# A change to a kernel

A Trainium2 kernel in raw Bass. Each change is traced through the code before it is run; then its result is given, and at the end why.

## The inputs

From the reference program:

~~~python
D_MODEL = 2048
BATCH = 1
SEQ = 256
DEPTH = 1
PLE_DIM = 256
D_FF = 5632
EPS = 1e-6
MLA_HEADS = 8
QK_NOPE = 128
QK_ROPE = 64
QK_HEAD = QK_NOPE + QK_ROPE
V_HEAD = 128
Q_LORA = 512
KV_LORA = 256
ROPE_BASE = 10000.0
Q_BLOCK = 128
MLA_OUT = MLA_HEADS * V_HEAD
MLA_IN = Q_LORA + KV_LORA + QK_ROPE
RWKV_HEAD = 64
RWKV_HEADS = 16
RWKV_DIM = RWKV_HEADS * RWKV_HEAD
DECAY_LORA = 64
AAA_LORA = 64
GATE_LORA = 128
GN_EPS = 64e-5
RWKV_IN = 3 * RWKV_DIM + DECAY_LORA + AAA_LORA + GATE_LORA
D_MIX = MLA_OUT + RWKV_DIM
D_IN = MLA_IN + RWKV_IN
kernel_name = "hymba_mla_rwkv7_macaron_ple"
~~~

The reference program's inputs, by name, type and shape:

~~~text
x: float32 [1, 256, 2048]
p: float32 [1, 1, 256, 256]
norm_ffn1: float32 [1, 2048]
w1_gate: float32 [1, 2048, 5632]
w1_up: float32 [1, 2048, 5632]
w1_down: float32 [1, 5632, 2048]
norm_mix: float32 [1, 2048]
w_in: float32 [1, 2048, 4160]
q_a_norm: float32 [1, 512]
w_q_b: float32 [1, 512, 1536]
kv_a_norm: float32 [1, 256]
w_kv_b: float32 [1, 256, 2048]
q_norm: float32 [1, 192]
k_norm: float32 [1, 192]
mu_shift: float32 [1, 3328]
w0: float32 [1, 1024]
w_w2: float32 [1, 64, 1024]
a0: float32 [1, 1024]
w_a2: float32 [1, 64, 1024]
w_g2: float32 [1, 128, 1024]
k_k: float32 [1, 1024]
k_a: float32 [1, 1024]
r_k: float32 [1, 16, 64]
ln_x_w: float32 [1, 1024]
ln_x_b: float32 [1, 1024]
w_out: float32 [1, 2048, 2048]
norm_ffn2: float32 [1, 2048]
w2_gate: float32 [1, 2048, 5632]
w2_up: float32 [1, 2048, 5632]
w2_down: float32 [1, 5632, 2048]
norm_ple: float32 [1, 2048]
w_ple_gate: float32 [1, 2048, 2048]
w_ple_proj: float32 [1, 256, 2048]
~~~

## The kernel

This version passes the check below. Parts that the changes do not touch are left out, as marked.

~~~python
from contextlib import ExitStack
import numpy as np
import concourse.bass as bass
from concourse import mybir
F32 = mybir.dt.float32
F32R = mybir.dt.float32r
U32 = mybir.dt.uint32
ALU = mybir.AluOpType
ACT = mybir.ActivationFunctionType
X_AXIS = mybir.AxisListType.X
P = 128
SEQ, D, FF, PLE = 256, 2048, 5632, 256
TT = SEQ // P
# ... lines 14 to 19 left out
RH, RN = 16, 64
# ... lines 21 to 25 left out
CHUNK = 64
NCHUNK = SEQ // CHUNK
# ... lines 28 to 53 left out
def constant_table():
    s, t = np.arange(P)[:, None], np.arange(P)[None, :]
    same = (s // CHUNK) == (t // CHUNK)
    cs, ct = s % CHUNK, np.arange(CHUNK)[None, :]
    rate = -np.exp(-0.5)
    parts = {
        "ident": s == t,
        "cum_in": rate * (same & (s <= t)),
        "cum_ex": rate * (same & (s < t)),
        "cum_all": rate * ((s // CHUNK) == np.arange(2)[None, :]),
# ... lines 64 to 70 stand in the diff
    }
    freq = (1.0 / (10000.0 ** (np.arange(0, ROPE, 2, dtype=np.float32) / np.float32(ROPE)))).astype(np.float32)
    ang = np.arange(SEQ, dtype=np.float32)[:, None] * freq[None, :]
    for name, f in (("cos", np.cos), ("sin", np.sin)):
        parts[name] = f(ang).astype(np.float32).reshape(TT, P, HALF).transpose(1, 0, 2).reshape(P, TT * HALF)
    for l in LEVELS:
        odd = np.array([c for c in range(CHUNK) if (c // l) % 2])
        even = np.array([c for c in range(CHUNK) if not (c // l) % 2])
# ... lines 79 to 84 left out
def hybrid_layer(nc, table, w, out):
    where = constant_table()[1]
    ctx = ExitStack()
    with ctx:
# ... lines 89 to 95 left out
        def sb(name, shape, dt=F32, at=None):
            if at is None:
                at = base[0]
                base[0] += -(-size(shape) // 64) * 64
                assert base[0] <= limit, (name, base[0] - limit)
            return nc.alloc_sbuf_tensor_at(name, shape, dt, offset=at)
# ... lines 102 to 119 left out
        def const(name):
            a, n = where[name]
            return con[:, a:a + n]
# ... lines 123 to 168 left out
        B_ = sb("B_", [P, TT, 256])
        Kd = sb("Kd", [P, TT, 256])
        R_ = sb("R_", [P, TT, 256])
        vv = sb("vv", [P, TT, 256])
# ... lines 173 to 175 left out
        ART = sb("ART", [P, 2, TT, 2, P])
        BT = sb("BT", [P, 2, SEQ])
        KT = sb("KT", [P, 2, SEQ])
        X = sb("X", [P, 8, CHUNK], at=HT)
        Q = sb("Q", [P, 8, CHUNK], at=HT + 4096)
# ... lines 181 to 197 stand in the diff
        base[0] = WHI0
        zz = sb("zz", [P, TT, 3, 256])
        pv3 = sb("pv3", [P, TT, 3, 256])
        gc = sb("gc", [P, 6, 256])
# ... lines 202 to 212 left out
        PS = ctx.enter_context(nc.psum_tensor("PS", [P, 8, COLS], F32))
        ident = const("ident")
        def sem(name):
            return ctx.enter_context(nc.semaphore(name))
        gain_loaded, ident_loaded, gains_loaded, con_loaded = map(
            sem, ("gain_loaded", "ident_loaded", "gains_loaded", "con_loaded"))
        x_loaded = [sem(f"x_loaded{q}") for q in range(4)]
        first_hi_ready, first_lo_ready, table_loaded = map(sem, ("first_hi_ready", "first_lo_ready", "table_loaded"))
        raw_loaded = [sem(f"raw_loaded{k}") for k in range(RAW)]
        hi_ready, lo_ready, block_used = map(sem, ("hi_ready", "lo_ready", "block_used"))
        gains_turned, banks_read = sem("gains_turned"), sem("banks_read")
        xT_turned, xT_hi_ready, xT_ready = map(sem, ("xT_turned", "xT_hi_ready", "xT_ready"))
        squares, var_ready, rstd_ready = sem("squares"), sem("var_ready"), sem("rstd_ready")
        qk_var, qk_rstd = sem("qk_var"), sem("qk_rstd")
        silu_ready, h_ready, h_turned, hT_hi_ready, hT_ready = map(
            sem, ("silu_ready", "h_ready", "h_turned", "hT_hi_ready", "hT_ready"))
        vec, pool_chain, zero_row = sem("vec"), sem("pool_chain"), sem("zero_row")
        z_evac, lora_stored, zero_stored = sem("z_evac"), sem("lora_stored"), sem("zero_stored")
        z_stored = [sem(f"z_stored{k}") for k in range(2)]
        lora_loaded, gqk_loaded = sem("lora_loaded"), sem("gqk_loaded")
        lora_mixed, lora_curved, lora_turned, lora_ready = map(sem, ("lora_mixed", "lora_curved", "lora_turned", "lora_ready"))
        lat_squares, lat_turned, lat_hi, lat_ready = map(sem, ("lat_squares", "lat_turned", "lat_hi", "lat_ready"))
        q_evac, kv_evac, q_squares, q_summed, k_squares = map(sem, ("q_evac", "kv_evac", "q_squares", "q_summed", "k_squares"))
        qkn_ready, v4_ready, qk_turned, qT_ready, kT_ready = map(sem, ("qkn_ready", "v4_ready", "qk_turned", "qT_ready", "kT_ready"))
        scored, neg_max, exps, probs_ready, probs_turned, kn_ready = map(
            sem, ("scored", "neg_max", "exps", "probs_ready", "probs_turned", "kn_ready"))
        PT_a, PT_v, attended, head_hi, heads_out = map(sem, ("PT_a", "PT_v", "attended", "head_hi", "heads_out"))
        group_loaded, norm_loaded, lora_out, gates_ready, exps_ready = map(
            sem, ("group_loaded", "norm_loaded", "lora_out", "gates_ready", "exps_ready"))
# ... lines 242 to 255 stand in the diff
        block = ctx.enter_context(nc.Block())
        def f32(t):
            return t.bitcast(F32)
        READ_FFN1, READ_OUT, READ_FFN2 = 2, 2 + 4 * NFF, 6 + 4 * NFF
        def load_block(sp, n, src, it=0):
# ... lines 261 to 265 left out
        def split_hi(act, n, it=0):
# ... lines 267 to 272 left out
            nc.scalar.activation(whi[:, n % WHI, 0:wd], raw[:, n % RAW, 0:wd], ACT.Copy).then_inc(hi_ready, 1)
        def split_lo(dve, n, it=0):
# ... lines 275 to 280 left out
            nc.vector.tensor_tensor(wlo[:, n % WLO, 0:wd], raw[:, n % RAW, 0:wd], f32(whi[:, n % WHI, 0:wd]),
                                    ALU.subtract).then_inc(lo_ready, 1)
# ... lines 283 to 311 left out
        def xT_parts_hi(act, k, units):
            for u in units:
                act.wait_ge(xT_turned, 8 * k + u + 1)
                for j in range(2):
                    kt = 2 * u + j
                    ins = nc.scalar.activation(xT_hi[:, kt, :], PS[:, turn_bank(k, u), j * SEQ:(j + 1) * SEQ], ACT.Copy,
                                               scale=gains[:, 16 * k + kt:16 * k + kt + 1])
# ... lines 319 to 372 left out
        def pe_ffn(pe, f, B):
# ... lines 374 to 382 left out
            if f == 0:
# ... lines 384 to 386 left out
                nc.tensor.transpose(PS[:, 7, 0:70], gain_rows[:, :], ident[0:70, 0:70]).then_inc(gains_turned, 1)
# ... lines 388 to 398 left out
        def hT_part_hi(act, f, i, it=0, dst=None, b=6):
            act.wait_ge(h_turned, NFF * f + i + 1 + it)
            nc.scalar.activation((dst or hT_hi)[:, :, :].rearrange("p (b j) s -> p b (j s)", b=2), PS[:, b:b + 2, :],
                                 ACT.Copy).then_inc(hT_hi_ready, 1)
        def act_start(act):
            nc.scalar.activation(gate_step[:, 2:3], gains[:, 0:1], ACT.Copy).then_inc(table_loaded, 1)
            xT_parts_hi(act, 0, (0, 1))
            act.wait_ge(raw_loaded[0], 16)
            for c, done in ((slice(0, BLK // 2), first_hi_ready), (slice(BLK // 2, BLK), hi_ready)):
                nc.scalar.activation(whi[:, 0, c], raw[:, 0, c], ACT.Copy).then_inc(done, 1)
# ... lines 409 to 450 left out
        def hT_part_lo(dve, f, i, it=0, dst=None, hi=None, b=6):
            dve.wait_ge(hT_hi_ready, NFF * f + i + 1 + it)
            nc.vector.tensor_tensor((dst or hT_lo)[:, :, :].rearrange("p (b j) s -> p b (j s)", b=2), PS[:, b:b + 2, :],
                                    f32((hi or hT_hi)[:, :, :]).rearrange("p (b j) s -> p b (j s)", b=2),
                                    ALU.subtract).then_inc(hT_ready, 1)
# ... lines 456 to 462 left out
        def dve_start(dve):
            xT_parts_lo(dve, 0, (0, 1))
            for c, begun, done in ((slice(0, BLK // 2), first_hi_ready, first_lo_ready), (slice(BLK // 2, BLK), hi_ready, lo_ready)):
                dve.wait_ge(begun, 1)
                nc.vector.tensor_tensor(wlo[:, 0, c], raw[:, 0, c], f32(whi[:, 0, c]), ALU.subtract).then_inc(done, 1)
# ... lines 468 to 565 left out
        def act_w_in(act):
            xT_parts_hi(act, 1, (4, 5))
            for s in range(4 * NEARLY):
# ... lines 569 to 588 left out
                if s == 25:
                    act.wait_ge(lat_turned, 1)
                    for kt in range(6):
                        dst = hT_hi[:, kt, :] if kt < 4 else kvT_hi[:, kt - 4, :]
                        ins = nc.scalar.activation(dst, PS[:, kt // 2, (kt % 2) * SEQ:(kt % 2 + 1) * SEQ], ACT.Copy,
                                                   scale=gains[:, 64 + kt:65 + kt])
# ... lines 595 to 606 left out
            for half in range(2):
                act.wait_ge(block_used, KVB + half + 1)
                for g in range(2):
                    for t in range(TT):
                        c = (2 * half + g) * COLS
                        ins = nc.scalar.activation(kv[:, t, c:c + COLS], PS[:, 4 * half + 2 * g + t, :], ACT.Copy,
                                                   scale=rstd[:, 10 + t:11 + t])
# ... lines 614 to 662 left out
        def dve_w_in(dve):
            xT_parts_lo(dve, 1, (4, 5))
            for s in range(4 * NEARLY):
# ... lines 666 to 672 left out
                if s == 9:
# ... lines 674 to 677 left out
                    nc.vector.tensor_tensor(zl[:, :, :], zl[:, :, :], pl[:, :, :], ALU.add).then_inc(lora_mixed, 1)
# ... lines 679 to 704 left out
            nc.vector.tensor_scalar(ssq[:, 0, :, :], ssq[:, 0, :, :], 1.0 / QK, EPS, ALU.mult, ALU.add).then_inc(qk_var, 1)
# ... lines 706 to 714 left out
            nc.vector.tensor_scalar(ssq[:, 1, :, :], ssq[:, 1, :, :], 1.0 / QK, EPS, ALU.mult, ALU.add).then_inc(qk_var, 1)
# ... lines 716 to 732 left out
        def pe_mla(pe):
            for it in range(HEADS // 4):
# ... lines 735 to 737 left out
                for side, src in ((0, qn), (1, kn)):
                    pe.wait_ge(qkn_ready, 2 * it + side + 1)
                    if it and side == 0:
                        pe.wait_ge(heads_out, it)
# ... lines 742 to 778 left out
        def act_mla(act):
            for it in range(HEADS // 4):
                if it:
                    act.wait_ge(attended, it)
                nc.scalar.activation(v4[:, :, :, :],
                                     kv[:, :, :].rearrange("p t (h d) -> p t h d", h=HEADS)[:, :, slice(4 * it, 4 * it + 4), NOPE:],
                                     ACT.Copy).then_inc(v4_ready, 1)
                act.wait_ge(qk_turned, 2 * it + 1)
                nc.scalar.activation(qT[:, :, :].rearrange("p (b j) s -> p b (j s)", b=2), PS[:, 0:2, :], ACT.Copy).then_inc(qT_ready, 1)
                nc.scalar.activation(qrT[0:ROPE, :, :].rearrange("p (b j) s -> p b (j s)", b=2), PS[0:ROPE, 2:4, :], ACT.Copy).then_inc(qT_ready, 1)
# ... lines 789 to 794 left out
                for k in (0, 2):
                    act.wait_ge(probs_turned, 3 * it + k + 1)
                    nc.scalar.activation(PT[:, k, :, :], PS[:, 4 + k, :].rearrange("p (h s) -> p h s", h=4), ACT.Copy).then_inc(PT_a, 1)
                act.wait_ge(attended, it + 1)
                nc.scalar.activation(xT_hi[:, slice(4 * it, 4 * it + 4), :], PS[:, 0:2, :].rearrange("p b (j s) -> p (b j) s", j=2),
                                     ACT.Copy).then_inc(head_hi, 1)
        def dve_mla(dve, front):
            for it in range(HEADS // 4):
# ... lines 803 to 825 left out
                nc.vector.tensor_tensor(xT_lo[:, slice(4 * it, 4 * it + 4), :], PS[:, 0:2, :].rearrange("p b (j s) -> p (b j) s", j=2),
                                        hi, ALU.subtract).then_inc(heads_out, 1)
        GROUPS = RH // 4
        def pool_aux(pool):
# ... lines 830 to 842 left out
            pool.dma_start(mul[:, :], w["mu_shift"][3 * RD:].unsqueeze(0).broadcast_to([P, LORA])).then_inc(lora_loaded, 16)
            pool.dma_start(gqk[:, 0, :], w["q_norm"].unsqueeze(0).broadcast_to([P, QK])).then_inc(gqk_loaded, 16)
            pool.dma_start(gqk[:, 1, :], w["k_norm"].unsqueeze(0).broadcast_to([P, QK])).then_inc(gqk_loaded, 16)
# ... lines 846 to 866 left out
        def pool_rwkv(pool):
# ... lines 868 to 873 left out
            def shift(r):
                pool.wait_ge(group_loaded, LOADS * r + LOADS)
                for k in (1, 0, 2):
                    tt(pv3[:, :, k, :], pv3[:, :, k, :], zz[:, :, k, :], ALU.subtract)
                    tt(pv3[:, :, k, :], pv3[:, :, k, :], bc_t(gc[:, k, :]), ALU.mult)
                    g.tensor_tensor(zz[:, :, k, :], zz[:, :, k, :], pv3[:, :, k, :], ALU.add).then_inc(shift_ready, 1)
# ... lines 880 to 890 stand in the diff
                pool.wait_ge(bonus_ready, r + 1)
                pool.wait_ge(norm_loaded, 32 * r + 32)
                tt(b, b, bc_t(lnc[:, 1, :]), ALU.add)
                tt(b, b, k, ALU.mult)
                g.tensor_tensor(k, k, bc_t(lnc[:, 0, :]), ALU.mult).then_inc(norm_used, 1)
            def finish(r):
                pool.wait_ge(out_centred, r + 1)
                pool.wait_ge(norm_used, r + 1)
                if r:
                    pool.wait_ge(heads_out, 2 + r)
                tt(og[:, :, :], oo[:, :, :], gg[:, r % 2, :, :], ALU.mult)
                pool.wait_ge(out_var, r + 1)
                power(hsg[:, 1, :], "minus_half", out_pow)
                if r < GROUPS - 2:
                    key_norm(r + 2)
                pool.wait_ge(out_pow, r + 1)
                tt(by_head(og[:, :, :]), by_head(og[:, :, :]), per_head(hsg[:, 1, :]), ALU.mult)
# ... lines 908 to 920 stand in the diff
                finish(r)
        def rwkv_loads(sp, r):
            cols = bass.ds(256 * r, 256)
            for k in range(3):
# ... lines 925 to 927 left out
                sp.dma_start(gc[:, k, :], w["mu_shift"][c].unsqueeze(0).broadcast_to([P, 256])).then_inc(group_loaded, 16)
            for k, name in enumerate(("k_k", "k_a", "r_k")):
                v = w[name] if name != "r_k" else w[name].rearrange("h n -> (h n)")
                sp.dma_start(gc[:, 3 + k, :], v[cols].unsqueeze(0).broadcast_to([P, 256])).then_inc(group_loaded, 16)
            for k, (m, b) in enumerate((("w_w2", "w0"), ("w_a2", "a0"))):
                sp.dma_start(wl3[0:64, k, :], w[m][:, cols]).then_inc(group_loaded, 16)
                sp.dma_start(wl3[64:65, k, :], w[b][cols].unsqueeze(0)).then_inc(group_loaded, 16)
            sp.dma_start(wl3[:, 2, :], w["w_g2"][:, cols]).then_inc(group_loaded, 16)
        def norm_loads(sp, r):
            for k, name in enumerate(("ln_x_w", "ln_x_b")):
                sp.dma_start(lnc[:, k, :], w[name][bass.ds(256 * r, 256)].unsqueeze(0).broadcast_to([P, 256])).then_inc(norm_loaded, 16)
        def sp_rwkv(sp):
# ... lines 940 to 943 left out
            sp.wait_ge(heads_out, 2)
# ... lines 945 to 948 left out
            for r in range(1, GROUPS):
                sp.wait_ge(norm_used, r)
                norm_loads(sp, r)
                if r < GROUPS - 1:
# ... lines 953 to 958 stand in the diff
        def odd_cols(a, l):
            return a.rearrange("p s (b two l) -> p s b two l", two=2, l=l)[:, :, :, 1, :]
        def even_cols(a, l):
            return a.rearrange("p s (b two l) -> p s b two l", two=2, l=l)[:, :, :, 0, :]
        HALF_BANKS = ((6, 4), (7, 5))
        def pe_gates(pe, r, part):
            if part == 0:
                if r:
                    pe.wait_ge(ak_ready, 2 * r)
                else:
                    pe.wait_ge(heads_out, 2)
# ... lines 970 to 974 left out
            elif part == 1:
                pe.wait_ge(gates_ready, 2 * r + 2)
                for t in range(TT):
                    nc.tensor.matmul(PS[:, 0, t * 256:(t + 1) * 256], lora_t[:, 2, t * P:(t + 1) * P], wl3[:, 2, :],
                                     start=True, stop=True)
                    ins = nc.tensor.matmul(PS[:, 1, t * 256:(t + 1) * 256], const("cum_in"), sigw[:, t, :], start=True, stop=True)
            else:
                pe.wait_ge(exps_ready, 5 * r + 3)
                for t in range(TT):
                    nc.tensor.matmul(PS[:, 0, t * 256:(t + 1) * 256], const("cum_ex"), sigw[:, t, :], start=True, stop=True)
                    for pr in range(2):
                        ins = nc.tensor.matmul(PS[:, 1, pr * 4 + 2 * t:pr * 4 + 2 * t + 2], sigw[:, t, pr * P:(pr + 1) * P],
                                               const("cum_all"), start=True, stop=True)
# ... lines 988 to 998 stand in the diff
            return slice(k * CHUNK, (k + 1) * CHUNK)
        def head(t, pr, par):
            return 4 * t + 2 * pr + par, slice((2 * pr + par) * RN, (2 * pr + par + 1) * RN)
        def score_products(bank, left):
            for t in range(TT):
                for pr in range(2):
                    for c in range(2):
                        for par in range(2):
                            tokens = slice(t * P + c * CHUNK, t * P + (c + 1) * CHUNK)
                            ins = nc.tensor.matmul(PS[half(c), bank + par, (2 * t + pr) * P:(2 * t + pr + 1) * P],
                                                   left[half(par), pr, tokens], ART[half(par), pr, t, :, half(c)],
                                                   start=True, stop=True)
            return ins
# ... lines 1012 to 1019 stand in the diff
        def by_chunks(bank, s, out_col, a, a_cols, b, start=True, stop=True):
            for c in range(2):
                ins = nc.tensor.matmul(PS[half(c), bank, out_col:out_col + CHUNK], a[half(c), s, a_cols], b[half(c)],
# ... lines 1023 to 1041 left out
        def own_tokens(pe, t):
            for pr in range(2):
                for par in range(2):
                    sy, cc = head(t, pr, par)
                    ins = by_chunks(6 + t, sy, cc.start, AB, half(1), U[:, t, cc], start=False, stop=(pr, par) == (1, 1))
            ins.then_inc(ou_done, 1)
        def pe_state(pe, r, nxt):
            pe.wait_ge(ak_ready, 2 * r + 2)
            pe.wait_ge(v_handed, r + 1)
            for s, t, pr, par in systems():
                sy, cc = head(t, pr, par)
# ... lines 1053 to 1055 left out
            for t in range(TT):
                for pr in range(2):
                    for c in range(2):
                        for par in range(2):
                            sy, cc = head(t, pr, par)
                            ins = nc.tensor.matmul(PS[half(par), 4 + c, (2 * pr + t) * CHUNK:(2 * pr + t + 1) * CHUNK],
                                                   alpha[half(c), t, cc], X[half(c), sy, :], start=True, stop=True)
            ins.then_inc(w1_done, 1)
            pe.wait_ge(y_ready, 2 * r + 2)
            for s, t, pr, par in systems():
                sy, cc = head(t, pr, par)
# ... lines 1067 to 1095 stand in the diff
                    for pr in range(2):
                        for par in range(2):
                            sy, cc = head(c, pr, par)
                            by_chunks(6 + c, sy, cc.start, AK, half(1), vv[:, c, cc], start=(pr, par) == (0, 0), stop=False)
                if c == 2:
# ... lines 1101 to 1113 stand in the diff
            for pr in range(2):
                for t in range(TT):
                    ins = nc.tensor.transpose(PS[:, 3, (2 * pr + t) * P:(2 * pr + t + 1) * P], og[:, t, pr * P:(pr + 1) * P], ident)
            ins.then_inc(o_turned, 1)
# ... lines 1118 to 1120 left out
        def pe_rwkv(pe):
            for part in range(3):
                pe_gates(pe, 0, part)
            pe.wait_ge(exps_ready, 5)
# ... lines 1125 to 1128 left out
            for it in range(GROUPS):
                nxt = it + 1 if it < GROUPS - 1 else None
                pe_inverse(pe, it, LATER[:2], nxt)
                if it:
                    pe_out(pe, it - 1)
                pe_inverse(pe, it, LATER[2:], nxt)
                pe_state(pe, it, nxt)
# ... lines 1136 to 1142 stand in the diff
            w_out_block(pe, 2)
        def tiles(a):
            return a.rearrange("p (t c) -> p t c", t=TT)
        def act_gates(act, r, part):
            act.wait_ge(lora_out, 3 * r + part + 1)
# ... lines 1148 to 1150 left out
            elif part == 1:
                if r >= 2:
                    act.wait_ge(o_ready, r - 1)
                nc.scalar.activation(gg[:, r % 2, :, :], tiles(PS[:, 0, :]), ACT.Copy).then_inc(exps_ready, 1)
                nc.scalar.activation(pinv[:, :, :], tiles(PS[:, 1, :]), ACT.Exp, scale=-1.0).then_inc(exps_ready, 1)
# ... lines 1156 to 1170 stand in the diff
            nc.scalar.activation(vv[:, :, :], zz[:, :, 2, :], ACT.Copy).then_inc(v_handed, 1)
            nc.scalar.activation(X[:, :, :], const("ident_chunk").unsqueeze(1).broadcast_to([P, 8, CHUNK]), ACT.Copy).then_inc(xinit, 1)
        def act_inverse(act, r, levels, nxt):
            for n in levels:
                l = INV[n]
                for h in range(2):
                    act.wait_ge(inv_q, 10 * r + 2 * n + h + 1)
                    nc.scalar.activation(even_cols(Q[:, 4 * h:4 * h + 4, :], l),
                                         even_cols(PS[:, HALF_BANKS[h][0], 0:256].rearrange("p (s c) -> p s c", s=4), l),
                                         ACT.Copy).then_inc(inv_qs, 1)
                if nxt is not None and n in LATER:
                    act_gates(act, nxt, n - LATER[0])
                if nxt is None and n in LATER[:2]:
                    act.wait_ge(front_ready, 4 * GROUPS)
                    split_hi(act, WOUT + n - LATER[0])
        def act_state(act, r, nxt):
            act.wait_ge(y_done, r + 1)
            for t in range(TT):
# ... lines 1189 to 1199 stand in the diff
            act.wait_ge(o_turned, r + 1)
            nc.scalar.activation(xT_hi[:, bass.ds(2 * r + HEADS, 2), :], PS[:, 3, :].rearrange("p (a s) -> p a s", a=2),
                                 ACT.Copy).then_inc(head_hi, 1)
        def act_rwkv(act):
# ... lines 1204 to 1219 left out
        def dve_rwkv(dve):
# ... lines 1221 to 1225 left out
            def front(r, step):
                r_, k_, v_ = zz[:, :, 0, :], zz[:, :, 1, :], zz[:, :, 2, :]
                if step == 0:
                    dve.wait_ge(shift_ready, 3 * r + 1)
# ... lines 1230 to 1242 left out
                elif step == 4:
                    dve.wait_ge(shift_ready, 3 * r + 2)
                    tt(tmn[:, :, :], r_, k2[:, :, :], ALU.mult)
                    tt(tmn[:, :, :], tmn[:, :, :], bc_t(gc[:, 5, :]), ALU.mult)
                elif step == 5:
                    chain(v.reduce_sum(hsf[:, 1, :], by_head(tmn[:, :, :]), axis=X_AXIS))
                    dve.wait_ge(shift_ready, 3 * r + 3)
                    if r >= 2:
                        dve.wait_ge(o_ready, r - 1)
                    v.tensor_tensor(bonus[:, r % 2, :, :].rearrange("p t (h n) -> p t h n", n=RN), v_.rearrange("p t (h n) -> p t h n", n=RN),
                                    hsf[:, 1, :].rearrange("p (t h) -> p t h", t=TT).unsqueeze(3).broadcast_to([P, TT, 4, RN]),
                                    ALU.mult).then_inc(bonus_ready, 1)
            STEPS = 6
            def with_decay(r, k):
                o, a, b = ((alpha, pex, kk[:, :, :]), (R_, pin, zz[:, :, 0, :]), (B_, pinv, bb[:, :, :]), (Kd, pinv, k2[:, :, :]))[k]
                v.tensor_tensor(o[:, :, :], a[:, :, :], b, ALU.mult).then_inc(front_ready, 1)
            def joins(l, k, n):
                return const(f"join{l}")[:, 32 * k:32 * k + 32].rearrange("p (b l) -> p b l", l=l).unsqueeze(1).broadcast_to(
# ... lines 1261 to 1269 stand in the diff
                        v.tensor_tensor(dst[:, :, :].rearrange("p (x par) c -> p x par c", par=2)[:, :, par, :],
                                        PS[:, b0 + par, :].rearrange("p (x c) -> p x c", x=4),
                                        const(mask).unsqueeze(1).broadcast_to([P, 4, P]), ALU.mult).then_inc(ready, 1)
                masked(AB, "mask_b", ab_done, ab_ready, 4)
# ... lines 1274 to 1276 left out
                v.copy_predicated(odd_cols(X[:, :, :], 1), joins(1, 0, 8), odd_cols(AB[:, :, 0:CHUNK], 1)).then_inc(up_ready, 1)
# ... lines 1278 to 1282 left out
            def inverse(r, levels, nxt, before):
                for n in levels:
                    l, last = INV[n], n == len(INV) - 1
                    for h in range(2):
# ... lines 1287 to 1298 left out
                        elif n in LATER[:2] and h == 1:
                            dve.wait_ge(front_ready, 4 * GROUPS)
                            split_lo(dve, WOUT + n - LATER[0])
                        if before is not None and (n, h) == (0, 1):
                            out_centre(before)
            def state(r, nxt):
                v.memset(S[:, :, :], 0.0).then_inc(s_ready, 1)
                dve.wait_ge(w1_done, r + 1)
                v.tensor_copy(W1T[:, :, :, :].rearrange("p a t (c n) -> p c (a t) n", c=2),
                              PS[:, 4:6, 0:256].rearrange("p c (x n) -> p c x n", x=4)).then_inc(w1_ready, 1)
# ... lines 1309 to 1330 stand in the diff
                ins.then_inc(ou_read, 1)
                dve.wait_ge(ou_read, r + 1)
            def out_centre(r):
                o_ = oo[:, :, :]
                chain(v.reduce_sum(hsg[:, 0, :], by_head(o_), axis=X_AXIS))
                chain(v.tensor_scalar(hsg[:, 0, :], hsg[:, 0, :], 1.0 / RN, None, ALU.mult))
                v.tensor_tensor(by_head(o_), by_head(o_), per_head(hsg[:, 0, :]), ALU.subtract).then_inc(out_centred, 1)
                dve.wait_ge(out_centred, r + 1)
                tt(tmp[:, :, :], o_, o_, ALU.mult)
                chain(v.reduce_sum(hsg[:, 1, :], by_head(tmp[:, :, :]), axis=X_AXIS))
                v.tensor_scalar(hsg[:, 1, :], hsg[:, 1, :], 1.0 / RN, GN_EPS, ALU.mult, ALU.add).then_inc(out_var, 1)
            def out_lo(r):
                dve.wait_ge(head_hi, 3 + r)
                v.tensor_tensor(xT_lo[:, bass.ds(2 * r + HEADS, 2), :], PS[:, 3, :].rearrange("p (a s) -> p a s", a=2),
                                f32(xT_hi[:, bass.ds(2 * r + HEADS, 2), :]), ALU.subtract).then_inc(heads_out, 1)
# ... lines 1346 to 1349 left out
            dve.wait_ge(exps_ready, 5)
# ... lines 1351 to 1383 left out
        def _(sp):
            sp.dma_start(ident, table[:, 0:P]).then_inc(ident_loaded, 16)
# ... lines 1386 to 1439 left out
        def _(pool):
# ... lines 1441 to 1447 left out
            pool.wait_ge(heads_out, 2 + GROUPS)
# ... lines 1449 to 1453 left out
        def _(pe):
            pe.wait_ge(ident_loaded, 16)
            pe.wait_ge(gain_loaded, 16)
            nc.tensor.transpose(PS[:, 7, 0:16], gain_rows[0:16, :], ident[0:16, 0:16]).then_inc(gains_turned, 1)
# ... lines 1458 to 1461 left out
            pe.wait_ge(heads_out, 2 + GROUPS)
# ... lines 1463 to 1495 left out
        def _(act):
# ... lines 1497 to 1501 left out
            for s in range(1, 16):
                split_hi(act, WOUT + s + 2)
                if s == 8:
                    act.wait_ge(p_turned, 1)
                    nc.scalar.activation(hT_hi[:, 0:2, :], PS[:, 0, :].rearrange("p (k s) -> p k s", k=2), ACT.Copy).then_inc(p_hi, 1)
            for half in range(2):
                split_hi(act, PROJ + half + 2)
                act.wait_ge(block_used, PROJ + half + 1)
# ... lines 1510 to 1515 left out
            def gate_out(j):
# ... lines 1517 to 1519 left out
                for t in range(TT):
                    ins = nc.scalar.activation(gate_s[:, j % 2, t, :], PS[:, CHUNK_BANKS[j % 2][t], :], ACT.Sigmoid,
                                               scale=rstd[:, 6 + t:7 + t])
# ... lines 1523 to 1534 left out
            for t, c in LAST_PIECES:
                act.wait_ge((first_tile_done, block_used)[t], (1, GATE + 16)[t])
                nc.scalar.activation(gate_s[:, 1, t, c.start - D + COLS:c.stop - D + COLS],
                                     PS[:, CHUNK_BANKS[1][t], c.start - D + COLS:c.stop - D + COLS],
                                     ACT.Sigmoid, scale=rstd[:, 6 + t:7 + t]).then_inc(gate_ready, 1)
        @block.vector
        def _(dve):
# ... lines 1542 to 1598 left out
~~~

## The check

Each version is built for the chip and then run in the instruction-level simulator with its race detector on. The run must end, and the outputs must be finite and agree with the reference within bounds. A version can fail by a data race, a semaphore race, a deadlock, NaN or inf, wrong values, a read of memory that it has not written, or a refusal by the build. The simulator fills memory that was never written with NaN and refuses most reads of bytes that still belong to an earlier tile.

## Change 1, to the kernel above

~~~diff
--- before.py
+++ after.py
@@ -64,7 +64,6 @@
         "mask_b": np.concatenate([-1.0 * (cs < ct), cs <= ct], 1),
         "mask_k": np.concatenate([cs < ct, cs <= ct], 1),
         "ident_chunk": cs == ct,
-        "two_heads": (s // RN) == (t // RN),
         "half": np.full((P, 1), 0.5),
         "minus_half": np.full((P, 1), -0.5),
         "causal": np.concatenate([np.zeros((P, P)), np.where(t <= s, 0.0, -1e30)], 1),
@@ -181,17 +180,16 @@
         XT = sb("XT", [P, 8, CHUNK])
         AB = sb("AB", [P, 8, 2 * CHUNK])
         AK = sb("AK", [P, 8, 2 * CHUNK])
-        PCM = sb("PCM", [P, NCHUNK, 2, P])
         Y = sb("Y", [P, 8, RN])
-        W2 = sb("W2", [P, TT, 256])
         W1T = sb("W1T", [P, 2, TT, P])
         U = sb("U", [P, TT, 256])
-        S = sb("S", [P, 2, P])
+        S = sb("S", [P, 2, RN])
+        SP = sb("SP", [P, 2, RN])
         oo = sb("oo", [P, TT, 256])
         tmp = sb("tmp", [P, TT, 256])
         og = sb("og", [P, TT, 256])
         hsg = sb("hsg", [P, 2, 8])
-        pc = sb("pc", [P, 2, NCHUNK])
+        pc = sb("pc", [P, 2, 2, NCHUNK])
         base[0] = RAW0 + 4 * BLK * ((WOUT + 2) % RAW)
         wl3 = sb("wl3", [P, 3, 256])
         hsf = sb("hsf", [P, 2, 8])
@@ -242,14 +240,14 @@
         kk_var, kk_pow, out_var, out_pow = map(sem, ("kk_var", "kk_pow", "out_var", "out_pow"))
         norm_used, front_ready, v_handed, turned, AR_a, AR_v = map(
             sem, ("norm_used", "front_ready", "v_handed", "turned", "AR_a", "AR_v"))
-        shift_ready, bonus_ready, PCM_ready, out_centred = map(sem, ("shift_ready", "bonus_ready", "PCM_ready", "out_centred"))
+        shift_ready, bonus_ready, decayed, out_centred = map(sem, ("shift_ready", "bonus_ready", "decayed", "out_centred"))
         ab_done, ak_done, ab_ready, ak_ready = map(sem, ("ab_done", "ak_done", "ab_ready", "ak_ready"))
         xinit, inv_q, inv_qs, inv_x = map(sem, ("xinit", "inv_q", "inv_qs", "inv_x"))
         low_ready, up_ready = sem("low_ready"), sem("up_ready")
         y_done, y_ready, w1_done, w1_ready, w2_done, w2_ready = map(
             sem, ("y_done", "y_ready", "w1_done", "w1_ready", "w2_done", "w2_ready"))
-        ws_done, u_ready, rs_copied, ds_done, s_ready, ou_done, ou_read = map(
-            sem, ("ws_done", "u_ready", "rs_copied", "ds_done", "s_ready", "ou_done", "ou_read"))
+        ws_done, u_ready, rs_done, rs_copied, ds_done, s_ready, ou_done, ou_read = map(
+            sem, ("ws_done", "u_ready", "rs_done", "rs_copied", "ds_done", "s_ready", "ou_done", "ou_read"))
         o_ready, o_turned = sem("o_ready"), sem("o_turned")
         proj_evac, p_loaded, p_turned, p_hi, p_ready, gate_ready, y_added, stored, first_tile_done = map(
             sem, ("proj_evac", "p_loaded", "p_turned", "p_hi", "p_ready", "gate_ready", "y_added", "stored", "first_tile_done"))
@@ -880,11 +878,6 @@
             def key_norm(r):
                 pool.wait_ge(kk_var, r + 1)
                 power(hsf[:, 0, :], "half", kk_pow)
-            def chunk_decay(r):
-                pool.wait_ge(exps_ready, 5 * r + 5)
-                g.tensor_tensor(PCM[:, :, :, :], const("two_heads").unsqueeze(1).unsqueeze(1).broadcast_to([P, NCHUNK, 2, P]),
-                                pc[:, :, :].rearrange("p a c -> p c a").unsqueeze(3).broadcast_to([P, NCHUNK, 2, P]),
-                                ALU.mult).then_inc(PCM_ready, 1)
             def gate_ahead(r):
                 b, k = bonus[:, r % 2, :, :], gg[:, r % 2, :, :]
                 pool.wait_ge(exps_ready, 5 * r + 3)
@@ -908,13 +901,9 @@
                 g.tensor_tensor(og[:, :, :], og[:, :, :], bonus[:, r % 2, :, :], ALU.add).then_inc(o_ready, 1)
             shift(0)
             key_norm(0)
-            chunk_decay(0)
             shift(1)
             key_norm(1)
             for r in range(GROUPS):
-                if r < GROUPS - 1:
-                    pool.wait_ge(s_ready, 4 * r + 4)
-                    chunk_decay(r + 1)
                 gate_ahead(r)
                 if r < GROUPS - 2:
                     shift(r + 2)
@@ -953,6 +942,8 @@
                     sp.wait_ge(v_handed, r + 1)
                     sp.wait_ge(front_ready, 4 * r + 4)
                     rwkv_loads(sp, r + 1)
+            sp.wait_ge(lora_out, 3 * GROUPS)
+            sp.wait_ge(bonus_ready, GROUPS)
         LOADS = 16 * (9 + 3 + 4 + 1)
         INV = LEVELS[1:]
         EARLY, LATER = (0, 1), (2, 3, 4)
@@ -988,11 +979,16 @@
             ins.then_inc(lora_out, 1)
         def systems(lo=0, hi=8):
             return [(s, s // 4, (s // 2) % 2, s % 2) for s in range(lo, hi)]
+        TURN_BANKS, READ_BANKS = (3, 0, 3, 2), (1, 2)
         def turn(pe, r, k):
             pe.wait_ge(front_ready, 4 * r + k + 1)
+            if k == 2:
+                pe.wait_ge(AR_a, 2 * r + 1)
+            if k == 3 and r:
+                pe.wait_ge(rs_copied, 2 * r)
             for pr in range(2):
                 for t in range(TT):
-                    ins = nc.tensor.transpose(PS[:, (k + 2) % 4, (2 * pr + t) * P:(2 * pr + t + 1) * P],
+                    ins = nc.tensor.transpose(PS[:, TURN_BANKS[k], (2 * pr + t) * P:(2 * pr + t + 1) * P],
                                               (alpha, R_, B_, Kd)[k][:, t, pr * P:(pr + 1) * P], ident)
             ins.then_inc(turned, 1)
         def half(k):
@@ -1012,8 +1008,6 @@
         def pe_scores(pe, r):
             pe.wait_ge(AR_a, 2 * r + 2)
             pe.wait_ge(AR_v, 2 * r + 1)
-            if r:
-                pe.wait_ge(rs_copied, 4 * r)
             score_products(4, BT).then_inc(ab_done, 1)
             pe.wait_ge(AR_v, 2 * r + 2)
             score_products(0, KT).then_inc(ak_done, 1)
@@ -1067,29 +1061,36 @@
                 ins = by_chunks(6 + t, sy, cc.start, X, half(0), Y[:, sy, :])
             ins.then_inc(w2_done, 1)
             pe.wait_ge(w1_ready, r + 1)
+            pe.wait_ge(s_ready, 4 * r + 1)
+            if nxt is not None:
+                pe.wait_ge(exps_ready, 5 * nxt + 5)
+            if r:
+                pe.wait_ge(heads_out, 2 + r)
             for c in range(NCHUNK):
-                t, rows = c // 2, slice((c % 2) * CHUNK, (c % 2 + 1) * CHUNK)
-                pe.wait_ge(s_ready, 4 * r + c + 1)
-                for pr in range(2):
-                    ins = nc.tensor.matmul(PS[:, 4, pr * P:(pr + 1) * P], W1T[:, pr, t, :], S[:, pr, :], start=True, stop=True)
-                ins.then_inc(ws_done, 1)
+                t, rows = c // 2, half(c % 2)
+                pairs = [(pr, par, slice(pr * RN, (pr + 1) * RN), head(t, pr, par)[1]) for pr in range(2) for par in range(2)]
                 if c:
-                    pe.wait_ge(rs_copied, 4 * r + c)
-                for pr in range(2):
-                    ins = nc.tensor.matmul(PS[:, 5, pr * P:(pr + 1) * P], ART[:, pr, t, 1, :], S[:, pr, :], start=True, stop=True)
-                ins.then_inc(ws_done, 1)
-                if c == 0 and nxt is not None:
-                    pe.wait_ge(exps_ready, 5 * nxt + 5)
+                    pe.wait_ge(s_ready, 4 * r + c + 1)
+                    for pr, par, out_cols, cc in pairs:
+                        ins = nc.tensor.matmul(PS[rows, 4 + par, out_cols], W1T[half(par), pr, t, rows], S[half(par), pr, :],
+                                               start=True, stop=True)
+                    ins.then_inc(ws_done, 1)
+                if c == 2:
+                    pe.wait_ge(rs_copied, 2 * r + 1)
+                for pr, par, _, cc in pairs:
+                    ins = nc.tensor.matmul(PS[rows, READ_BANKS[par], (2 * t + pr) * RN:(2 * t + pr + 1) * RN],
+                                           ART[half(par), pr, t, 1, rows], S[half(par), pr, :], start=True, stop=True)
+                if c % 2:
+                    ins.then_inc(rs_done, 1)
                 if c < NCHUNK - 1:
-                    for pr in range(2):
-                        nc.tensor.matmul(PS[:, pr, 0:P], ident, S[:, pr, :], start=True, stop=False)
-                    for pr in range(2):
-                        cc = slice(pr * P, (pr + 1) * P)
-                        nc.tensor.matmul(PS[:, pr, 0:P], Kd[rows, t, cc], vv[rows, t, cc], start=False, stop=False)
-                    pe.wait_ge(u_ready, 4 * r + c + 1)
-                    for pr in range(2):
-                        cc = slice(pr * P, (pr + 1) * P)
-                        ins = nc.tensor.matmul(PS[:, pr, 0:P], B_[rows, t, cc], U[rows, t, cc], start=False, stop=True)
+                    for pr, par, out_cols, cc in pairs:
+                        nc.tensor.matmul(PS[half(par), 0, out_cols], Kd[rows, t, cc], vv[rows, t, cc], start=pr == 0, stop=False)
+                    if c:
+                        pe.wait_ge(u_ready, 3 * r + c)
+                    else:
+                        pe.wait_ge(w2_ready, 2 * r + 1)
+                    for pr, par, out_cols, cc in pairs:
+                        ins = nc.tensor.matmul(PS[half(par), 0, out_cols], B_[rows, t, cc], U[rows, t, cc], start=False, stop=pr == 1)
                     ins.then_inc(ds_done, 1)
                 if c < 2:
                     pe.wait_ge(w2_ready, 2 * r + c + 1)
@@ -1101,13 +1102,10 @@
                     own_tokens(pe, 0)
                 if nxt is not None and c == 1:
                     turn(pe, nxt, 0)
-                if nxt is not None and c == 2:
-                    pe.wait_ge(heads_out, 2 + r)
-                    turn(pe, nxt, 1)
             if nxt is not None:
-                turn(pe, nxt, 2)
-                turn(pe, nxt, 3)
-            pe.wait_ge(u_ready, 4 * r + 4)
+                for k in range(1, 4):
+                    turn(pe, nxt, k)
+            pe.wait_ge(u_ready, 3 * r + 3)
             own_tokens(pe, 1)
         def pe_out(pe, r):
             pe.wait_ge(o_ready, r + 1)
@@ -1136,7 +1134,6 @@
                 if nxt is not None:
                     pe_scores(pe, nxt)
                     pe_inverse(pe, nxt, EARLY, None)
-            pe.wait_ge(rs_copied, 4 * GROUPS)
             w_out_block(pe, 0)
             w_out_block(pe, 1)
             pe_out(pe, GROUPS - 1)
@@ -1156,15 +1153,15 @@
                 nc.scalar.activation(pin[:, :, :], tiles(PS[:, 1, :]), ACT.Exp).then_inc(exps_ready, 1)
             else:
                 nc.scalar.activation(pex[:, :, :], tiles(PS[:, 0, :]), ACT.Exp).then_inc(exps_ready, 1)
-                nc.scalar.activation(pc[:, :, :], PS[:, 1, 0:8].rearrange("p (a c) -> p a c", a=2), ACT.Exp).then_inc(exps_ready, 1)
+                nc.scalar.activation(pc[:, r % 2, :, :], PS[:, 1, 0:8].rearrange("p (a c) -> p a c", a=2), ACT.Exp).then_inc(exps_ready, 1)
         def act_alpha(act, r):
             act.wait_ge(turned, 4 * r + 1)
-            nc.scalar.activation(ART[:, :, :, 0, :], PS[:, 2, :].rearrange("p (a t c) -> p a t c", a=2, t=TT), ACT.Copy).then_inc(AR_a, 1)
+            nc.scalar.activation(ART[:, :, :, 0, :], PS[:, 3, :].rearrange("p (a t c) -> p a t c", a=2, t=TT), ACT.Copy).then_inc(AR_a, 1)
         def act_scores(act, r, before):
             if before is None:
                 act_alpha(act, r)
             act.wait_ge(turned, 4 * r + 3)
-            nc.scalar.activation(BT[:, :, :], PS[:, 0, :].rearrange("p (a c) -> p a c", a=2), ACT.Copy).then_inc(AR_a, 1)
+            nc.scalar.activation(BT[:, :, :], PS[:, 3, :].rearrange("p (a c) -> p a c", a=2), ACT.Copy).then_inc(AR_a, 1)
             if before is not None:
                 act.wait_ge(ou_done, 2 * before + 2)
             act.wait_ge(bonus_ready, r + 1)
@@ -1189,11 +1186,18 @@
                 nc.scalar.activation(Y[:, 4 * t:4 * t + 4, :].rearrange("p s c -> p (s c)"), PS[:, 6 + t, 0:256], ACT.Copy).then_inc(y_ready, 1)
             act.wait_ge(w2_done, r + 1)
             for t in range(TT):
-                nc.scalar.activation(W2[:, t, :], PS[:, 6 + t, 0:256], ACT.Copy).then_inc(w2_ready, 1)
-            for c in range(NCHUNK):
-                rows = slice((c % 2) * CHUNK, (c % 2 + 1) * CHUNK)
-                act.wait_ge(ws_done, 8 * r + 2 * c + 2)
-                nc.scalar.activation(oo[rows, c // 2, :], PS[rows, 5, 0:256], ACT.Copy).then_inc(rs_copied, 1)
+                nc.scalar.activation(U[:, t, :], PS[:, 6 + t, 0:256], ACT.Copy, scale=-1.0).then_inc(w2_ready, 1)
+            for c in range(1, NCHUNK):
+                if c < NCHUNK - 1:
+                    act.wait_ge(s_ready, 4 * r + c + 1)
+                    for pr in range(2):
+                        ins = nc.scalar.activation(SP[:, pr, :], S[:, pr, :], ACT.Copy, scale=pc[:, r % 2, pr, c:c + 1])
+                    ins.then_inc(decayed, 1)
+                if c % 2:
+                    act.wait_ge(rs_done, 2 * r + c // 2 + 1)
+                    nc.scalar.activation(oo[:, c // 2, :].rearrange("p (pr par n) -> p par pr n", pr=2, par=2),
+                                         PS[:, 1:3, (c // 2) * P:(c // 2 + 1) * P].rearrange("p b (pr n) -> p b pr n", pr=2),
+                                         ACT.Copy).then_inc(rs_copied, 1)
                 if nxt is not None and c == 1:
                     act_alpha(act, nxt)
         def act_out(act, r):
@@ -1261,9 +1265,9 @@
                     [P, n, 32 // l, l]).bitcast(U32)
             def scores(r):
                 dve.wait_ge(turned, 4 * r + 2)
-                v.tensor_copy(ART[:, :, :, 1, :], PS[:, 3, :].rearrange("p (a t c) -> p a t c", a=2, t=TT)).then_inc(AR_v, 1)
+                v.tensor_copy(ART[:, :, :, 1, :], PS[:, 0, :].rearrange("p (a t c) -> p a t c", a=2, t=TT)).then_inc(AR_v, 1)
                 dve.wait_ge(turned, 4 * r + 4)
-                v.tensor_copy(KT[:, :, :], PS[:, 1, :].rearrange("p (a c) -> p a c", a=2)).then_inc(AR_v, 1)
+                v.tensor_copy(KT[:, :, :], PS[:, 2, :].rearrange("p (a c) -> p a c", a=2)).then_inc(AR_v, 1)
                 def masked(dst, mask, done, ready, b0):
                     dve.wait_ge(done, r + 1)
                     for par in range(2):
@@ -1309,22 +1313,29 @@
                 dve.wait_ge(w2_ready, 2 * r + 2)
                 for c in range(NCHUNK):
                     rows = slice((c % 2) * CHUNK, (c % 2 + 1) * CHUNK)
-                    dve.wait_ge(ws_done, 8 * r + 2 * c + 1)
-                    v.scalar_tensor_tensor(U[rows, c // 2, :], PS[rows, 4, 0:256], -1.0, W2[rows, c // 2, :],
-                                           ALU.mult, ALU.subtract).then_inc(u_ready, 1)
+                    if c:
+                        u = U[rows, c // 2, :].rearrange("p (pr par n) -> p par pr n", pr=2, par=2)
+                        dve.wait_ge(ws_done, 3 * r + c)
+                        v.tensor_tensor(u, u, PS[rows, 4:6, 0:P].rearrange("p b (pr n) -> p b pr n", pr=2),
+                                        ALU.subtract).then_inc(u_ready, 1)
                     if c < NCHUNK - 1:
+                        dve.wait_ge(ds_done, 3 * r + c + 1)
                         if c == 0:
-                            dve.wait_ge(PCM_ready, r + 1)
-                        dve.wait_ge(ds_done, 3 * r + c + 1)
-                        v.tensor_tensor(S[:, :, :], PS[:, 0:2, 0:P], PCM[:, c, :, :],
-                                        ALU.mult).then_inc(s_ready, 1)
+                            v.tensor_tensor(S[:, :, :], PS[:, 0, 0:P].rearrange("p (pr n) -> p pr n", pr=2),
+                                            pc[:, r % 2, :, 0:1].broadcast_to([P, 2, RN]), ALU.mult).then_inc(s_ready, 1)
+                        else:
+                            dve.wait_ge(decayed, 2 * r + c)
+                            for pr in range(2):
+                                ins = v.scalar_tensor_tensor(S[:, pr, :], PS[:, 0, pr * RN:(pr + 1) * RN], pc[:, r % 2, pr, c:c + 1],
+                                                             SP[:, pr, :], ALU.mult, ALU.add)
+                            ins.then_inc(s_ready, 1)
                     if nxt is not None:
                         if c == 0:
                             dve.wait_ge(exps_ready, 5 * nxt + 5)
                         for k in ((0,), (1,), (2, 3), ())[c]:
                             with_decay(nxt, k)
             def add_inner(r):
-                dve.wait_ge(rs_copied, 4 * r + 4)
+                dve.wait_ge(rs_copied, 2 * r + 2)
                 for t in range(TT):
                     dve.wait_ge(ou_done, 2 * r + t + 1)
                     ins = v.tensor_tensor(oo[:, t, :], oo[:, t, :], PS[:, 6 + t, 0:256], ALU.add)
~~~

### Trace

1. The hunks in order.
 - Constants: `two_heads` goes (128 columns).
 - Buffers: `PCM` and `W2` go, `S` becomes [P,2,64], `SP` is new, `pc` gains a slot dimension.
 - Semaphores: `PCM_ready` is replaced by `decayed`; `rs_done` is new.
 - Pool: `chunk_decay` and its `s_ready` wait go.
 - SP queue: two closing waits, on `lora_out` and `bonus_ready`.
 - `turn`: banks become (3,0,3,2), with two new waits.
 - `pe_scores`: the `rs_copied` wait goes.
 - `pe_state`: the recurrence is split per head, over banks 0, 1, 2, 4, 5.
 - `pe_rwkv`: the `rs_copied` wait before `w_out_block` goes.
 - ACT: `pc` slots, alpha and BT from bank 3, U written as -W2, SP, paired `oo` copies.
 - DVE: R from bank 0, K from bank 2, new U and S updates, new `add_inner` count.

2. Space and names. Per partition 4096 + 2048 bytes go; S and SP together equal the old S, and `pc` grows from 32 to 64 bytes inside one 64-byte pad. The region shrinks. The printed code no longer uses `two_heads`, `PCM` or `W2`.

3. Counts per group r. `s_ready`: memset plus three, so PE's `4 * r + c + 1` is met for c=0..3. `ws_done`: c=1,2,3, and DVE waits `3 * r + c`. `u_ready` gives three; PE waits 3r+1 and 3r+2, then 3r+3 at the end. `ds_done` gives three, c=0..2. `decayed` gives two, and DVE waits 2r+1 and 2r+2. `rs_done` and `rs_copied` give two each; ACT waits 2r+1 at c=1 and 2r+2 at c=3. For r=3 the last values are s 16, ws 12, rs 8. Each of these semaphores has one incrementing engine.

4. Arithmetic. Old: S = (S + ds)·p. New at c=0: S = ds·p0, right because S was zero. At c=1: `PS * pc + SP` with SP = S·p1, the same sum. Old U = -WS - W2; new U starts as -W2 and loses WS, with c=0 skipped because S is zero. Same values.

5. Indices. W1T at partition par·64+i, [pr, t, c·64+token], is read as `W1T[half(par), pr, t, rows]` against `S[half(par), pr, :]`: key by token, key by value. Output goes to bank 4+par, columns pr·64. DVE reads `PS[rows, 4:6, 0:P]` as (par, pr, n), and U is viewed as "(pr par n) -> par pr n", matching `head`'s (2pr+par)·64. The `oo` copy reads columns t·128 + pr·64 of banks 1 and 2, matching `(2 * t + pr) * RN`. These agree.

6. Do the accumulation bits hold in bank 0? For par=0, pr=0 has start=True and clears bank 0 over partitions 0–63; pr=1 with start=False finds clear bits at columns 64–127 and overwrites. par=1 does the same on 64–127. The later B_ products add. This is the Trainium skill's PSUM idiom of `first_mm` only on the first matmul in a bank × quadrant, with disjoint columns.

7. Do two row tiles meet in one bank × quadrant? W1T and ART products have row tile half(par), and banks 4+par and 1+par separate them. Bank 0 products of one chunk all use row tile `rows`; the next chunk's bank 0 matmuls follow an `s_ready` wait. The PSUM page's warning on row tiles is met.

8. Banks 4 and 5 across engines. Before c=1, DVE's W1T read is closed by `w1_ready`. The c=2 write follows the u_ready 3r+1 wait made at c=1; c=3 follows 3r+2. `pe_scores` of the next group follows `pe.wait_ge(u_ready, 3 * r + 3)`, so the removed wait is no longer needed there: ACT no longer reads bank 5.

9. Banks 1 and 2. ACT reads all quadrants after `rs_done`; the c=2 writes wait for `rs_copied, 2 * r + 1`. Turn 3 into bank 2 waits `rs_copied, 2 * r` under its own r = nxt, which is the previous group's second copy. The score products into bank 1 follow that. On entry, gate reads are closed by `exps_ready, 5 * nxt + 5`, mask reads by `ak_ready`, and K's read of bank 2 by the AR_v wait in `pe_scores`.

10. Banks 0 and 3. Turn 1 writes bank 0 after c=3, whose wait for s_ready 4r+4 covers DVE's last read of bank 0. Turn 0 into bank 3 at c=1 needs the previous group's output reads finished: `pe.wait_ge(heads_out, 2 + r)`. Turn 2 overwrites alpha's bank after `AR_a, 2 * r + 1`. `pe_out` comes after the AR_a 2r+2 wait.

11. Does the earlier `heads_out` wait deadlock? For r=1,2 the old code waited at c=2, before issuing c=3 on which DVE's and ACT's state loops depended. Neither printed loop calls the output steps, so these must run before the state calls. For r=3 the wait is new; the DVE and ACT outer loops are left out, and nothing printed treats the last `out_lo(2)` differently. The exps wait is met in `act_inverse`, before `act_state`.

12. Is there a cycle inside a group? PE c=0 needs the memset and w2_ready 2r+1, then gives ds. DVE makes S, which lets ACT make SP and PE run c=1. DVE c=1 needs u, ds and decayed 2r+1, and ACT signals that before waiting on rs_done. ACT's `act_alpha` waits for turn 0, which needs front_ready from DVE c=0. PE's c=2 then needs S and the first copy, both independent of alpha. Closed.

13. Buffer reuse. In its chunk loop DVE overwrites S after ds_done, which covers PE's reads until then, and after decayed, which covers ACT's. ACT rewrites SP at c=2 after s_ready 4r+3, covering DVE's reads. B_ and Kd for nxt are written after ds_done 3r+3. ART's R half is rewritten after turn 1, later than c=3's read because matmuls complete in order. ACT rewrites U in the next group after `ou_done, 2 * before + 2`, following own_tokens.

14. `pc` slots. Gates for nxt write the other slot; its last reader is state(r-1), closed in act_scores(r) through u_ready, own_tokens and ou_done. The write reaches DVE by exps_ready and returns to ACT through s_ready.

15. Pool without its s_ready wait. `gate_ahead(r)` has exps 5r+3, bonus_ready and norm_loaded for its inputs. `shift(r+2)` waits for group_loaded, whose loads follow front_ready 4(r+1)+4 and v_handed. The new SP waits need lora_out 12 and bonus_ready 4, both for group 3's gates and front, ahead of its score stage.

16. Operands. The new scalar_tensor_tensor reads one PSUM tensor, one SBUF tensor and a [P,1] scalar; the in-place subtract reads one PSUM tensor. ACT's scale is a [P,1] SBUF operand. All writes are fp32. Legal.

17. The removed wait before `w_out_block`: its banks are left out. The old wait covered ACT's bank 5 reads, and bank 5 is now closed by u_ready 3r+3. If the blocks used bank 1 or 2, ACT's last copy would race; no printed line shows it.

18. No fault follows from the printed lines. The riskiest new access is the c=2 write of banks 1 and 2 against ACT's copy, closed by `pe.wait_ge(rs_copied, 2 * r + 1)`. The remaining doubt is step 17's unseen banks and step 11's last group. The forecast is a pass.

Verdict before the run: it passes the check (chance of passing: 83 in 100).

### Result

The version passed the check. It also gave the right result on a Trainium2 chip.

## Why change 1 passed

A near version failed with a data race:

~~~text
RaceCondition: Single-core race (core 0)
WRITE(raw_49) without proper synchronization with prior op READ(wl3_126) which is PE instruction #5361, but this WRITE is only synchronized with PE instructions through #5334. The current op is SDMA packets on HWDGE queue of SP (qSPDynamicHW) engines 0,1,2,3,4,5,6,7,8,9,10,11,12,13,14,15 (#257 on engine 0).
Prior Instruction I-4195 :  PE Matmult out=[dt.float32@PS_set+256:[[4096, 128], [1, 256]]] in=[dt.float32@wl3_126_set+512:[[768, 128], [1, 256]], dt.float32@lora_t_72_set+640:[[768, 128], [1, 128]]] start_tensor_calc=True stop_tensor_calc=True tile_size=(128, 128) tile_position=(0, 0) 
[cut]
~~~

From that version to this one (the hunks that bear on the fault; 4 others are left out):

~~~diff
--- before.py
+++ after.py
@@ -943,4 +943,6 @@
                     sp.wait_ge(front_ready, 4 * r + 4)
                     rwkv_loads(sp, r + 1)
+            sp.wait_ge(lora_out, 3 * GROUPS)
+            sp.wait_ge(bonus_ready, GROUPS)
         LOADS = 16 * (9 + 3 + 4 + 1)
         INV = LEVELS[1:]
~~~

The riskiest place is SBUF reuse. `wl3` and `hsf` are laid in a raw slot (`base[0] = RAW0 + ...`), which SP later refills with weight blocks.

Before the change, SP was ordered indirectly. Its last loop trip waits `norm_used` 3, so Pool had ended `gate_ahead(2)`. Just before that, Pool waited `s_ready` 12 and ran `chunk_decay(3)`, which waits `exps_ready` 20. Group 3's gate matmuls feed those activations, so they had finished.

Deleting `chunk_decay` and its wait cuts that chain. SP's remaining printed waits, `norm_used` 3, `front_ready` 12 and `v_handed` 3, do not reach all of group 3's gates. `sp.wait_ge(lora_out, 3 * GROUPS)`, value 12, restores the order. `sp.wait_ge(bonus_ready, GROUPS)` covers DVE's last bonus read of `hsf`.

The near version lacks both. Its message names the pair: SP's write of `raw_49` against PE #5361, ordered only through #5334. Offsets 512 in `wl3` and 640 in `lora_t` identify the t=1 matmul of `pe_gates` part 1; group 3 is likely. The bank renumbering does not touch this pair.

The deciding rule is the message's: a DMA may not write bytes whose earlier read nothing orders before it. The waits come from the code. Each new wait alone was not run; the full version also ran correctly on the chip.

The trace in hindsight. The forecast was right, but the risk shown by the near run was not closed. Step 15 noted "The new SP waits need lora_out 12 and bonus_ready 4"; the counts are right, but it treated them only as waits that must be met. It examined Pool's inputs without following the deleted Pool wait through `norm_used` to SP and the raw slot. Step 18 therefore named another access as the riskiest.



Steps 11 and 17 left doubts resting on omitted lines. The pass settles them for this version in the simulator: the last `heads_out` wait is met, and no race was reported after the wait before `w_out_block` went. The chip's right result is one further observation.

To carry over. When a change deletes an engine's work and its waits, list the other queues that were ordered through that engine's later increments, and check every overlaid buffer they refill.
